# A change to a kernel

A Trainium2 kernel in raw Bass. Each change is traced through the code before it is run; then its result is given, and at the end why.

## The inputs

From the reference program:

~~~python
D_MODEL = 1024
BATCH = 1
SEQ = 128
DEPTH = 4
DEC_BATCH = 1
DEC_SEQ = 512
PAST_LEN = 128
GRID_W = 64
N_MIXERS = 3
N_HEADS = 16
N_KV_HEADS = 4
HEAD_DIM = D_MODEL // N_HEADS
Q_PER_KV = N_HEADS // N_KV_HEADS
QKV_DIM = (N_HEADS + 2 * N_KV_HEADS) * HEAD_DIM
WINDOW = 128
BLOCK = 128
ROPE_THETA = 10000.0
POOL_WINDOWS = (2, 4, 8, 16)
N_POOL_GROUPS = 4
POOL_GROUP_DIM = D_MODEL // N_POOL_GROUPS
N_FFT_GROUPS = 4
FFT_GROUP_DIM = D_MODEL // N_FFT_GROUPS
D_FF = ((8 * D_MODEL // 3 + 127) // 128) * 128
CONV_W = 3
EPS = 1e-6
NEG_INF = -1e30
N_ATTN_LAYERS = (DEPTH + 2) // 3
N_POOL_LAYERS = (DEPTH + 1) // 3
N_FFT_LAYERS = DEPTH // 3
kernel_name = 'hybrid_diffusion_prefix_trunk_step'
_drawn_inputs = setup_inputs
def setup_inputs(seed: int = 0) -> dict:
    key = jax.random.key(seed)
    ks = jax.random.split(key, 24)
    def nrm(k, shape, scale=1.0):
        return jax.random.normal(k, shape, jnp.float32) * scale
    cache_shape = (DEC_BATCH, N_ATTN_LAYERS, PAST_LEN, N_KV_HEADS, HEAD_DIM)
    return {
        'x_prompt': nrm(ks[0], (BATCH, SEQ, D_MODEL)),
        'x_sample': nrm(ks[1], (DEC_BATCH, DEC_SEQ, D_MODEL)),
        'cache_k': nrm(ks[2], cache_shape),
        'cache_v': nrm(ks[3], cache_shape),
        'c': nrm(ks[4], (DEC_BATCH, D_MODEL)),
        'c_ctx': nrm(ks[5], (D_MODEL,)),
        'norm_mix': 1.0 + nrm(ks[6], (DEPTH, D_MODEL), 0.1),
        'norm_ffn': 1.0 + nrm(ks[7], (DEPTH, D_MODEL), 0.1),
        'ada_w': nrm(ks[8], (DEPTH, D_MODEL, 6 * D_MODEL), 0.5 * D_MODEL ** -0.5),
        'ada_b': nrm(ks[9], (DEPTH, 6 * D_MODEL), 0.02),
        'attn_w_qkv': nrm(ks[10], (N_ATTN_LAYERS, D_MODEL, QKV_DIM), D_MODEL ** -0.5),
        'attn_q_norm': 1.0 + nrm(ks[11], (N_ATTN_LAYERS, HEAD_DIM), 0.1),
        'attn_k_norm': 1.0 + nrm(ks[12], (N_ATTN_LAYERS, HEAD_DIM), 0.1),
        'attn_sink': nrm(ks[13], (N_ATTN_LAYERS, N_HEADS)),
        'attn_w_o': nrm(ks[14], (N_ATTN_LAYERS, N_HEADS * HEAD_DIM, D_MODEL), (N_HEADS * HEAD_DIM) ** -0.5),
        'pool_w': nrm(ks[15], (N_POOL_LAYERS, N_POOL_GROUPS, POOL_GROUP_DIM, POOL_GROUP_DIM), POOL_GROUP_DIM ** -0.5),
        'pool_scale': 1.0 + nrm(ks[16], (N_POOL_LAYERS, D_MODEL), 0.1),
        'fnet_w': nrm(ks[17], (N_FFT_LAYERS, D_MODEL, D_MODEL), D_MODEL ** -0.5),
        'ffn_w_in': nrm(ks[18], (DEPTH, D_MODEL, 2 * D_FF), D_MODEL ** -0.5),
        'ffn_conv_w': nrm(ks[19], (DEPTH, CONV_W, 2 * D_FF), CONV_W ** -0.5),
        'ffn_conv_b': nrm(ks[20], (DEPTH, 2 * D_FF), 0.02),
        'ffn_w_out': nrm(ks[21], (DEPTH, D_FF, D_MODEL), D_FF ** -0.5),
    }
def setup_inputs(seed=0):
    import zlib
    import numpy as np
    out = dict(_drawn_inputs(seed))
    spreads = {}
    factors = {'cache_k': 3.174, 'attn_q_norm': 8.0, 'attn_sink': 8.0, 'ffn_conv_b': 5.079}
    for name, (base, spread) in spreads.items():
        noise = np.random.default_rng([zlib.crc32(name.encode()), seed]).standard_normal(out[name].shape)
        drawn = base * np.exp(spread * noise) if base else spread * noise
        out[name] = __import__('jax').numpy.asarray(drawn.astype(out[name].dtype))
    for name, factor in factors.items():
        out[name] = (out[name] * factor).astype(out[name].dtype)
    return out
~~~

## The kernel

This version passes the check below. Parts that the changes do not touch are left out, as marked.

~~~python
from contextlib import ExitStack
import numpy as np
import concourse.bass as bass
from concourse import mybir
F32 = mybir.dt.float32
F32R = mybir.dt.float32r
ALU = mybir.AluOpType
ACT = mybir.ActivationFunctionType
P = 128
D = 1024
KT = D // P
LAT, CTX = 512, 128
LAT0, CTX0 = 1, 514
NT = 642
TAIL = 256
MAIN = NT - TAIL
DEPTH = 4
KINDS = ("attn", "pool", "fnet", "attn")
HD = 64
NHEADS = 16
FCH = 258
FEVEN = FCH + CTX
ONE_BANKS = (7, 0, 1, 2, 3)
# ... lines 24 to 27 left out
AW = 256
NCH = 6 * D // AW
CT = AW // P
# ... lines 31 to 39 left out
FIRST_CHUNKS = 2 * D // AW
FIRST_PAIRS = FIRST_CHUNKS // 2
FIRST_BATCHES = FIRST_PAIRS + 1
# ... lines 43 to 51 left out
ROW_COLS = 32
SHIFT_AT = (0, CTX0 - 1)
# ... lines 54 to 56 left out
RMS0 = [sum(2 + (2 if k == "attn" else 0) for k in KINDS[:i]) for i in range(DEPTH)]
# ... lines 58 to 71 left out
def build(nc, t):
    with ExitStack() as ctx:
# ... lines 74 to 102 left out
        ident = sb("ident", [P, P])
# ... lines 104 to 135 left out
            qkv = sb("qkv", [P, 12, NT], F32, a)
            v_tok = sb("v_tok", [P, 5, 256], F32, a)
# ... lines 138 to 148 left out
        with ExitStack() as a:
            sb("unused_sums", [P, 12 * NT + 7 * 256 + 3 * LAT + 640 + 4 * 516], F32, a)
            q_sq = sb("q_sq", [P, 4, LAT + CTX], F32, a)
# ... lines 152 to 168 left out
        with ExitStack() as a:
            first_w = [sb(f"first_w{c}", [P, KT, AW], F32, a) for c in range(2, FIRST_CHUNKS)]
        stage_store = sb("stage_store", [P, 64 * 256 + 64])
        assert stage_store is not None and tmp_store is not None
        ps = ctx.enter_context(nc.psum_tensor("ps", [P, 8, 512], F32))
        INV_LAT, INV_CTX = 4, 5
# ... lines 175 to 181 stand in the diff
        shift_low = sem("shift_low")
        shift_put = sem("shift_put")
        shift_done = sem("shift_done")
        shift_added = sem("shift_added")
        conv_in = sem("conv_in")
        stage_in = sem("stage_in")
# ... lines 188 to 196 left out
        sq_made = sem("sq_made")
        sq_added = sem("sq_added")
        sum_done = sem("sum_done")
        heads_summed = sem("heads_summed")
# ... lines 201 to 203 left out
        q_root = sem("q_root")
# ... lines 205 to 210 left out
        qkv_out = sem("qkv_out")
# ... lines 212 to 238 left out
        qk_ready = sem("qk_ready")
        v_turned = sem("v_turned")
        v_ready = sem("v_ready")
        s_done = sem("s_done")
        max_made = sem("max_made")
# ... lines 244 to 277 left out
        def wait_taken(eng, u):
            eng.wait_ge(taken[u % 2], u // 2 + 1)
# ... lines 280 to 287 left out
        def explicit(layer, second):
            return KINDS[layer] in ("pool", "fnet") and not second
# ... lines 290 to 292 left out
        for layer, kind in enumerate(KINDS):
# ... lines 294 to 307 left out
        JOINED = ((LAT0, CTX0 - LAT0, 0), (CTX0, CTX, 1))
        N_SETUP = 7
        STAGE_IN = (5, 5, 5, 10)
        TOKEN_BLOCKS = [LAT0 + P * n for n in range(LAT // P)] + [CTX0]
# ... lines 312 to 314 left out
        SPAN = ((128, 512), (0, 512), (0, 512), (0, 384), (128, 256))
        BLOCKS = ((1, 2, 3), (0, 1, 2, 3), (0, 1, 2, 3), (0, 1, 2), (1,))
# ... lines 317 to 323 left out
        def first_chunk(p):
            return (p + FIRST_PAIRS) % FIRST_CHUNKS
# ... lines 326 to 333 stand in the diff
            return ps[:, 6 + (w % 2 if layer else 0), 0:P]
        block = ctx.enter_context(nc.Block())
        @block.sync
        def _(sp):
            def load_unit(u, par, k, src):
                if not isinstance(u, int) or u >= 2:
                    sp.wait_ge(lo_made, u - 1)
                sp.dma_start(w_raw[par][:, 0:k, :], src).then_inc(raw_in[par], 16)
            def load_units(u0, n):
                for u in range(u0, u0 + n):
                    k, arr, row = units[u]
                    load_unit(u, u % 2, k, arr[row].rearrange("p (k c) -> p k c", k=k))
            def load_chunk(c, par, src):
                if not isinstance(c, int) or c >= 2:
                    sp.wait_ge(ada_mm, c - 1)
                sp.dma_start(ada_w[par][:], src).then_inc(ada_in[par], 16)
# ... lines 350 to 443 left out
        def _(pool):
            pool.memset(ones[:], 1.0).then_inc(setup_done, 1)
            pool.memset(eps[:], EPS).then_inc(setup_done, 1)
            pool.memset(eps_wide[:], EPS * HD).then_inc(setup_done, 1)
# ... lines 448 to 456 left out
            for layer in range(DEPTH):
                for second in (False, True):
                    m = 2 * layer + second
                    for kk in range(1, KT if m else 1):
# ... lines 461 to 467 stand in the diff
                        else:
                            pool.tensor_tensor(sq_sum[:], sq_sum[:], sq[kk % 2][:], ALU.add).then_inc(sq_added, 1)
                    if KINDS[layer] == "attn" and not second:
                        a = layer // 3
# ... lines 472 to 482 stand in the diff
                                pool.wait_ge(t_done, 2 * (w - 2))
                            pool.wait_ge(q_root, 2 * a + tile // 4 + 1)
                            pool.tensor_tensor(prob[w % 3][:, :, end:end + 1].rearrange("p h c -> p (h c)"),
                                               sink[:, a, head:head + 5:4], q_rms[:, tile, nb, :],
                                               ALU.mult).then_inc(sink_put, 1)
        @block.tensor
        def _(pe):
            def products(par, kk, b, first, last, plain=False):
                main, wide = ps[:, 2 * par, 0:MAIN], ps[:, 2 * par + 1, :]
                wh, wl = w_hi[par][:, kk, :], w_lo[par][:, kk, :]
                if plain:
                    for n, (w, part) in enumerate(((wh, 0), (wh, 1), (wl, 0))):
                        pe.matmul(main, w, b[:, part, 0:MAIN], start=(first and n == 0), stop=(last and n == 2))
                        mm = pe.matmul(wide[:, 0:TAIL], w, b[:, part, MAIN:NT], start=(first and n == 0),
                                       stop=(last and n == 2))
                    return mm
                pe.matmul(main, wh, b[:, 0, 0:MAIN], start=first, stop=False)
                pe.matmul(main, wh, b[:, 1, 0:MAIN], start=False, stop=False)
                pe.matmul(wide, wh, b[:, :, MAIN:NT], start=first, stop=last, skip_group_check=True)
# ... lines 502 to 514 stand in the diff
                    if frees and kk < k - 1:
                        mm.then_inc(h_free, 1)
                mm.then_inc(unit_done, 1)
            def first_units(u, layer, second):
# ... lines 519 to 522 left out
                unit(u, 0, KT, h_tiles, made, u // 2, lambda: sum_squares(layer, second), 6)
# ... lines 524 to 526 left out
            def h_tiles(kk):
# ... lines 528 to 530 left out
            def first_tile(s, kk):
# ... lines 532 to 534 left out
                mm = products(s, kk, h_tiles(kk), kk == 0, kk == KT - 1)
                if kk == KT - 1:
                    mm.then_inc(unit_done, 1)
# ... lines 538 to 564 left out
            def keep_warm(n, out, tile=None):
                tile = ident[:] if tile is None else tile
                for _ in range(n):
                    pe.matmul(out, tile, tile, start=True, stop=True)
# ... lines 569 to 584 left out
            def sum_heads(layer, i):
                a = layer // 3
                pe.wait_ge(sq_made, SQ0[layer] + KT + i + 1)
                pe.wait_ge(rstd_made, 2 * layer + 1)
                if i:
                    pe.wait_ge(qk_normed, 2 * a + 1)
                block_sums(sq[i % 2], two_heads[:, 0:2], 2).then_inc(heads_summed, 1)
# ... lines 592 to 603 left out
            def turn_queries(layer, b):
                pe.wait_ge(q_rooted, 2 * (layer // 3) + b + 1)
                for tb in range(5):
                    out = ps[:, INV_LAT, tb * P:(tb + 1) * P] if tb < 4 else ps[:, INV_CTX, 0:P]
                    mm = pe.transpose(out, sq[b][:, tb * P:(tb + 1) * P], ident[:])
                mm.then_inc(q_turned, 1)
            def turn_heads(layer, i):
                turn_back(RMS0[layer] + 1 + i, 2)
            def chunk_turn(c):
                return c // 2 if c < 2 else c // 2 - (FIRST_CHUNKS - 2) // 2
# ... lines 614 to 663 left out
            keep_warm(3, ps[:, 7, 3 * P:4 * P])
            shift_products(1)
            pe.wait_ge(shift_put, 1)
            for layer, kind in enumerate(KINDS):
                u0 = UNIT0[layer]
                if explicit(layer, False):
                    sum_squares(layer, False)
                    turn_back(rms_base(layer, False))
                    keep_warm(IDLE_TILES[kind], ps[:, 7, 3 * P:4 * P])
                if kind == "attn":
# ... lines 674 to 711 stand in the diff
                                           start=True, stop=True)
                            if nb < 4:
# ... lines 714 to 725 stand in the diff
                                mm = pe.transpose(ps[:, 4 + hd, b * P:(b + 1) * P],
                                                  prob[w % 3][:, hd, b * P:(b + 1) * P], ident[:])
                            mm.then_inc(t_done, 1)
                    def values(w):
                        nb, tile = WORK[w - w0]
# ... lines 731 to 736 stand in the diff
                                kv = slice(HD * (2 * ga + hd), HD * (2 * ga + hd + 1))
                                own = KEYS[nb][0] <= b * P < KEYS[nb][1]
                                v = v_tok[:, FIRST_KEYS[nb] + b - KEYS[nb][0] // P, kv] if own else cv[:, kv]
                                mm = pe.matmul(out_bank(layer, w)[HD * hd:HD * hd + HD, :], v,
                                               probT[w % 3][hd][:, b * P:(b + 1) * P],
                                               start=(b == BLOCKS[nb][0]), stop=(b == BLOCKS[nb][-1]))
                        mm.then_inc(o_done, 1)
                    def first_output(kk):
                        if kk == 0:
                            pe.wait_ge(lo_made, u0 + 13)
                            pe.wait_ge(max_made, w0 + 39)
                        pe.wait_ge(ol_made, w0 + 4 * KT + kk + 1)
# ... lines 749 to 776 stand in the diff
                    for n in range(13, 20):
                        unit(u0 + n, n % 2, KT, h_tiles, None, (u0 + n) // 2, frees=(n == 19),
                             plain=(n == 19))
                elif kind == "pool":
                    def group_product(n):
# ... lines 782 to 787 left out
                        for tb in range(5):
                            at = TOKEN_BLOCKS[tb]
                            for kk in range(2):
                                mm = pe.matmul(ps[:, 4 + 2 * par + tb // 4, (tb % 4) * P:(tb % 4 + 1) * P],
                                               h_whole[:, 2 * g + kk, at:at + P], ada_w[0][:, n, kk * P:(kk + 1) * P],
                                               start=(kk == 0), stop=(kk == 1))
                        mm.then_inc(z_done, 1)
                    def pooling(n):
# ... lines 796 to 802 left out
                        for tb in range(5):
                            t0, t1 = POOL_SPAN[tb] if tb < 4 else (0, CTX)
                            mm = pe.matmul(ps[:, 2 * par + tb // 4, t0:t1], z[par][:, tb * P:(tb + 1) * P],
# ... lines 806 to 888 left out
        def _(act):
            def split_hi(u, par, k, turn):
                if not isinstance(u, int) or u >= 2:
                    act.wait_ge(unit_done, u - 1)
                act.wait_ge(raw_in[par], turn * 16 + 16)
                act.activation(w_hi[par][:, 0:k, :], w_raw[par][:, 0:k, :], ACT.Copy).then_inc(hi_made, 1)
            def tail_copy(u, par):
                act.wait_ge(unit_done, u + 1)
                act.activation(tail[par][:], ps[:, 2 * par + 1, TAIL:2 * TAIL], ACT.Copy).then_inc(tail_copied, 1)
# ... lines 898 to 900 left out
            def split_next(u, plain=False):
                if plain:
                    no_tail(u)
                else:
                    tail_copy(u, u % 2)
                if u + 2 < len(units):
                    split_hi(u + 2, u % 2, units[u + 2][0], (u + 2) // 2)
# ... lines 908 to 930 left out
            def root(i, done, used, scale, cols):
                act.wait_ge(done, used)
                if i:
                    act.wait_ge(inv_made, i)
                act.activation(rms[:, :, 0:cols],
                               ps[:, INV_CTX, SUMS].rearrange("p (b c) -> p b c", c=2)[:, :, 0:cols], ACT.Sqrt,
                               bias=eps[:, 0:1], scale=scale).then_inc(rms_made, 1)
            def query_rows(a, b):
                act.wait_ge(heads_summed, 4 * a + b + 3)
                act.activation(sq[b][:, 0:LAT], ps[:, INV_LAT, :], ACT.Sqrt, bias=eps_wide[:, 0:1], scale=1.0)
                act.activation(sq[b][:, LAT:LAT + CTX], ps[:, INV_CTX, 0:CTX], ACT.Sqrt, bias=eps_wide[:, 0:1],
                               scale=1.0).then_inc(q_rooted, 1)
            def query_rms(a, b):
                act.wait_ge(q_turned, 2 * a + b + 1)
                act.activation(q_rms[:, 4 * b:4 * b + 4, 0:4, :],
                               ps[:, INV_LAT, :].rearrange("p (b j r) -> p j b r", b=4, j=4)[:, :, :, 0:2], ACT.Copy)
                act.activation(q_rms[:, 4 * b:4 * b + 4, 4, :],
                               ps[:, INV_CTX, 0:P].rearrange("p (j r) -> p j r", j=4)[:, :, 0:2],
                               ACT.Copy).then_inc(q_root, 1)
# ... lines 950 to 1007 left out
            act.wait_ge(ada_done, FIRST_BATCHES)
# ... lines 1009 to 1015 left out
            for layer, kind in enumerate(KINDS):
                u0 = UNIT0[layer]
# ... lines 1018 to 1056 stand in the diff
                        lo, hi = SPAN[nb]
                        act.wait_ge(sink_put, w + 1)
                        act.wait_ge(max_made, w + 1)
                        for hd in range(2):
                            st = stat[:, w % 2, hd, :]
                            act.activation(prob[w % 3][:, hd, lo:hi + 1], prob[w % 3][:, hd, lo:hi + 1], ACT.Exp,
                                           bias=st[:, 1:2], scale=q_scale[:, tile, nb, hd:hd + 1],
                                           accum_out=st[:, 2:3]).then_inc(exp_made, 1)
                    def turned(w):
                        nb, _ = WORK[w - w0]
                        b0, b1 = BLOCKS[nb][0] * P, (BLOCKS[nb][-1] + 1) * P
                        if w - w0 >= 3:
                            act.wait_ge(o_done, w - 2)
                        for hd in range(2):
# ... lines 1071 to 1090 stand in the diff
                        for n in (2 * g, 2 * g + 1):
                            act.wait_ge(z_done, n + 1)
# ... lines 1093 to 1102 left out
                if kind == "fnet":
# ... lines 1104 to 1106 left out
                    def ab_highs(g):
                        if g >= 2:
                            act.wait_ge(two_done, 3 * (g - 1))
                        for tb in range(5):
                            act.wait_ge(one_done, 5 * g + tb + 1)
                            act.activation(ab_hi[g % 2][:, tb, :] if tb < 4 else ab_ctx[g % 2][:],
                                           ps[:, ONE_BANKS[tb], 0:FCH], ACT.Copy).then_inc(ab_high, 1)
# ... lines 1114 to 1228 left out
        def _(dve):
            own = Chain(dve, dve_own)
            def split_lo(u, par, k):
                dve.wait_ge(hi_made, u + 1)
                dve.tensor_tensor(w_lo[par][:, 0:k, :], w_raw[par][:, 0:k, :], w_hi[par][:, 0:k, :].bitcast(F32),
                                  ALU.subtract).then_inc(lo_made, 1)
            def split_next(u):
                if u + 2 < len(units):
                    split_lo(u + 2, u % 2, units[u + 2][0])
# ... lines 1238 to 1335 left out
            def add_square(layer, second, kk=KT - 1):
                dve.wait_ge(sq_made, sq_base(layer, second) + kk + 1)
                if layer or second or kk > 1:
                    dve.wait_ge(sq_added, (KT - 1) * (2 * layer + second) + kk - 1)
                dve.tensor_tensor(sq_sum[:], sq_sum[:], sq[kk % 2][:], ALU.add).then_inc(sq_added, 1)
            def norm(layer, second, first=0):
                m = 2 * layer + second
                r = rms_base(layer, second)
                if KINDS[layer] == "pool" and second:
                    add_square(layer, True)
                if first == 0:
# ... lines 1347 to 1354 stand in the diff
                    split_tables(range(4))
                dve.wait_ge(inv_turned, r + 1)
                dve.tensor_copy(rstd[:, LAT0:LAT0 + LAT], ps[:, INV_LAT, :])
                dve.tensor_copy(rstd[:, CTX0:CTX0 + CTX], ps[:, INV_CTX, 0:CTX]).then_inc(rstd_made, 1)
# ... lines 1359 to 1401 left out
            def rescale(u, par):
                dve.wait_ge(unit_done, u + 1)
                dve.tensor_tensor(scaled[par][:, 0:MAIN], ps[:, 2 * par, 0:MAIN], rstd[:, 0:MAIN], ALU.mult)
                add_tails(u, par)
                dve.tensor_tensor(scaled[par][:, MAIN:NT], tail[par][:], rstd[:, MAIN:NT],
                                  ALU.mult).then_inc(taken[par], 1)
            def add_shift(u):
                wait_taken(dve, u)
                dve.wait_ge(shift_done, u + 1)
                own.link(dve.tensor_copy(scaled[u][:, SHIFTS], shift_bank(u)[:, 0:2]))
                dve.tensor_tensor(scaled[u][:, SHIFTS], shift_bank(u)[:, 2:4], scaled[u][:, SHIFTS],
                                  ALU.add).then_inc(shift_added, 1)
# ... lines 1414 to 1470 left out
            for layer, kind in enumerate(KINDS):
# ... lines 1472 to 1480 left out
                if kind == "attn":
                    a = layer // 3
                    r0 = RMS0[layer] + 1
                    dve.wait_ge(stage_in, 16 * STAGE_IN[layer])
                    def rotate(i):
                        n = K0 + i
                        dve.wait_ge(inv_turned, r0 + i + 1)
                        dve.wait_ge(qkv_out, 12 * a + n + 1)
# ... lines 1489 to 1496 left out
                    def turn_pairs(lat):
# ... lines 1498 to 1500 left out
                        dve.tensor_tensor(lat, lat, swapped[:], ALU.add).then_inc(qk_ready, 1)
                    def query_tables():
                        dve.wait_ge(qk_ready, 10 * a + 2)
                        dve.tensor_scalar(rope_cos[:], rope_cos[:], head_gain[:, a, 0:1], None, ALU.mult)
                        dve.tensor_scalar(rope_sin[:], rope_sin[:], head_gain[:, a, 2:3], None,
                                          ALU.mult).then_inc(rope_made, 1)
                        dve.wait_ge(rope_made, a + 1)
                    def query(tile):
                        n = Q0 + tile
# ... lines 1510 to 1515 stand in the diff
                        dve.wait_ge(q_root, 2 * a + b + 1)
                        dve.reciprocal(q_scale[:, now, :, :], q_rms[:, now, :, :]).then_inc(q_inv, 1)
# ... lines 1518 to 1560 stand in the diff
                        if w - w0 < KT:
                            dve.wait_ge(q_scaled, 2 * a + tile // 4 + 1)
                        own.link(dve.tensor_tensor(st[:, :, 1], st[:, :, 0], neg_scale[:, tile, nb, :], ALU.mult))
                        dve.tensor_tensor(st[:, :, 1], st[:, :, 1], neg_sink[:, a, head:head + 5:4],
                                          ALU.min).then_inc(max_made, 1)
                    def normed(w):
                        nb, _ = WORK[w - w0]
                        lo, hi = SPAN[nb]
                        dve.wait_ge(exp_made, 2 * w + 2)
                        st = stat[:, w % 2, :, :]
                        own.link(dve.reciprocal(st[:, :, 5:6], st[:, :, 2:3]))
                        for hd in range(2):
                            dve.tensor_scalar(prob[w % 3][:, hd, lo:hi], prob[w % 3][:, hd, lo:hi],
                                              st[:, hd, 5:6], None, ALU.mult).then_inc(p_ready, 1)
                    def out_lo(w):
                        nb, tile = WORK[w - w0]
                        cols = slice(TOKEN_BLOCKS[nb], TOKEN_BLOCKS[nb] + P)
# ... lines 1578 to 1597 stand in the diff
                    mixed(u0 + 12, layer, gate)
                else:
                    if kind == "fnet":
                        def ab_lows(g):
                            if g >= 2:
                                dve.wait_ge(two_done, 3 * (g - 1))
                            for tb in range(4):
                                dve.wait_ge(ab_high, 5 * g + tb + 1)
                                dve.tensor_tensor(ab_lo[g % 2][:, tb, :], ps[:, ONE_BANKS[tb], 0:FCH],
                                                  ab_hi[g % 2][:, tb, :].bitcast(F32),
# ... lines 1608 to 1783 left out
def lay_out(i):
    def token_columns(lat, ctx_rows):
        out = np.zeros((P, KT, NT), np.float32)
        for rows, at in ((lat, LAT0), (ctx_rows, CTX0)):
# ... lines 1788 to 1801 left out
    cond[:, :, ROW_COLS - 2] = i["c"][0].reshape(KT, P).T
# ... lines 1803 to 1809 stand in the diff
    conv = column(conv)[:, :, :, pairs].transpose(0, 1, 3, 2).reshape(P, DEPTH * 2 * FT, 4)
    partner = np.arange(P) // 32 * 32 + (np.arange(P) + 16) % 32
# ... lines 1812 to 1814 left out
    slot = np.arange(P)
    mirrored = np.concatenate([np.concatenate([slot, np.where(slot == 0, P, 2 * P - slot)]) + 2 * P * g for g in range(4)])
# ... lines 1817 to 1854 left out
~~~

## The check

Each version is built for the chip and then run in the instruction-level simulator with its race detector on. The run must end, and the outputs must be finite and agree with the reference within bounds. A version can fail by a data race, a semaphore race, a deadlock, NaN or inf, wrong values, a read of memory that it has not written, or a refusal by the build. The simulator fills memory that was never written with NaN and refuses most reads of bytes that still belong to an earlier tile.

## Change 1, to the kernel above

~~~diff
--- before.py
+++ after.py
@@ -175,7 +175,7 @@
         SUMS = slice(256, 266)
         ADA_APART = ps[:, 6, 0:AW], ps[:, 7, 0:CT * ROW_COLS]
         ADA_SHARED = ps[:, 7, 0:AW], ps[:, 7, AW:AW + CT * ROW_COLS]
-        Q0, K0, V0 = 4, 2, 0
+        Q0, K0, V0 = 2, 0, 10
         const_in = sem("const_in")
         x_in = [sem(f"x_in{n}") for n in range(len(X_PARTS))]
         shift_high = sem("shift_high")
@@ -326,8 +326,10 @@
         def x_part(kk):
             return next(n for n, (_, end) in enumerate(X_PARTS) if kk < end)
         def chunk_of_work(layer, w):
-            c = FIRST_CHUNKS + (w if w < 2 else w // 2)
-            return c if layer == 0 and (w < 2 or w % 2 == 0 and w >= 4) and c < NCH else None
+            c = FIRST_CHUNKS + (w - 3 if w < 5 else w // 2 - 1)
+            return c if layer == 0 and (w in (3, 4) or w % 2 == 0 and w >= 6) and c < NCH else None
+        def score_bank(i):
+            return INV_LAT if i == 1 else 2 * (i % 2)
         def shift_bank(s):
             return ps[:, 6 + s, 0:4]
         def out_bank(layer, w):
@@ -461,7 +463,7 @@
                         pool.wait_ge(sq_made, sq_base(layer, second) + kk + 1)
                         if kk > 1:
                             pool.wait_ge(sq_added, (KT - 1) * m + kk - 1)
-                        if kk == KT - 1 and not explicit(layer, second):
+                        if second and kk == KT - 1:
                             continue
                         if kk == KT - 1 and explicit(layer, second):
                             pool.sem_inc(sq_added, 1)
@@ -472,11 +474,12 @@
                         w0 = 40 * a
                         if layer == 0:
                             pool.wait_ge(const_in, 16 * len(CONSTS))
-                        pool.wait_ge(qkv_out, 12 * (a + 1))
                         for w in range(w0, w0 + 40):
                             nb, tile = WORK[w - w0]
                             end = SPAN[nb][1]
                             head = 8 * (tile // 4) + tile % 4
+                            if w - w0 == 2:
+                                pool.wait_ge(qkv_out, 12 * (a + 1))
                             if w - w0 >= 3:
                                 pool.wait_ge(exp_made, 2 * (w - 2))
                             if end < 512:
@@ -502,13 +505,16 @@
                 pe.matmul(main, wl, b[:, 0, 0:MAIN], start=False, stop=last)
                 return pe.matmul(wide[:, 0:TAIL], wl, b[:, 0, MAIN:NT], start=False, stop=last,
                                  skip_group_check=True)
-            def unit(u, par, k, rhs, ready=None, prior=None, middle=None, at=None, frees=False, plain=False):
+            def unit(u, par, k, rhs, ready=None, prior=None, middle=None, at=None, frees=False, plain=False,
+                     between=None):
                 pe.wait_ge(lo_made, u + 1)
                 if prior is None or not isinstance(prior, int) or prior > 0:
                     pe.wait_ge(taken[par], prior)
                 for kk in range(k):
                     if middle and kk == (k // 2 if at is None else at):
                         middle()
+                    if between and kk in between:
+                        between[kk]()
                     if ready:
                         ready(kk)
                     mm = products(par, kk, rhs(kk), kk == 0, kk == k - 1, plain)
@@ -674,38 +680,23 @@
                     a = layer // 3
                     if layer:
                         first_units(u0, layer, False)
-                    for n in range(2, 12):
-                        unit(u0 + n, n % 2, KT, h_tiles, None, (u0 + n) // 2,
-                             {3: lambda: sum_heads(layer, 0), 4: lambda: sum_heads(layer, 1),
-                              8: lambda: sum_queries(layer, 0), 9: lambda: turn_queries(layer, 0)}.get(n),
-                             {8: KT - 1, 9: 5}.get(n))
-                        if n in (3, 4):
-                            turn_heads(layer, n - 3)
-                        if n in (5, 8):
-                            v = (n - 5) // 3
-                            pe.wait_ge(qkv_out, 12 * a + v + 1)
-                            if v or a:
-                                pe.wait_ge(v_ready, 2 * a + v)
-                            for tb in range(5):
-                                at = TOKEN_BLOCKS[tb]
-                                mm = pe.transpose(ps[:, 6 + tb // 4, (tb % 4) * P:(tb % 4 + 1) * P],
-                                                  qkv[:, V0 + v, at:at + P], ident[:])
-                            mm.then_inc(v_turned, 1)
-                    pe.wait_ge(v_ready, 2 * (a + 1))
-                    pe.wait_ge(stage_in, 16 * STAGE_IN[layer])
                     w0 = 40 * a
                     def scores(w):
                         nb, tile = WORK[w - w0]
                         ga = tile // 4
-                        if w - w0 >= 2:
+                        if w == w0:
+                            pe.wait_ge(stage_in, 16 * STAGE_IN[layer])
+                        if w - w0 in (0, 3):
+                            wait_taken(pe, u0 + (11 if w > w0 else 10))
+                        elif w == w0 + 1:
+                            pe.wait_ge(q_root, 2 * (a + 1))
+                        else:
                             pe.wait_ge(max_made, w - 1)
-                        if w - w0 < 2:
-                            wait_taken(pe, u0 + 10 + w - w0)
                         pe.wait_ge(qk_ready, 10 * a + tile + 3)
                         for hd in range(2):
                             rows = slice(HD * hd, HD * hd + HD)
                             q = qkv[rows, Q0 + tile, TOKEN_BLOCKS[nb]:TOKEN_BLOCKS[nb] + P]
-                            out = ps[:, 2 * (w % 2) + hd, :]
+                            out = ps[:, score_bank(w - w0) + hd, :]
                             lo, hi = KEYS[nb]
                             first = TOKEN_BLOCKS[FIRST_KEYS[nb]]
                             mm = pe.matmul(out[:, lo:hi], q, qkv[rows, K0 + ga, first:first + hi - lo],
@@ -714,12 +705,30 @@
                                 mm = pe.matmul(out[:, CACHED[nb]:CACHED[nb] + P], q, ck[rows, ga, :],
                                                start=True, stop=True)
                             mm.then_inc(s_done, 1)
+                    def turn_values(v):
+                        pe.wait_ge(qkv_out, 12 * a + V0 + v + 1)
+                        if v or a:
+                            pe.wait_ge(v_ready, 2 * a + v)
+                        for tb in range(5):
+                            at = TOKEN_BLOCKS[tb]
+                            mm = pe.transpose(ps[:, 6 + tb // 4, (tb % 4) * P:(tb % 4 + 1) * P],
+                                              qkv[:, V0 + v, at:at + P], ident[:])
+                        mm.then_inc(v_turned, 1)
+                    places = {2: {6: lambda: sum_heads(layer, 0)}, 3: {4: lambda: sum_heads(layer, 1)},
+                              6: {7: lambda: sum_queries(layer, 0)}, 7: {5: lambda: turn_queries(layer, 0)},
+                              10: {7: lambda: sum_queries(layer, 1)},
+                              11: {1: lambda: turn_queries(layer, 1), 4: lambda: scores(w0),
+                                   6: lambda: scores(w0 + 1)}}
+                    for n in range(2, 12):
+                        unit(u0 + n, n % 2, KT, h_tiles, None, (u0 + n) // 2, between=places.get(n))
+                        if n in (2, 3):
+                            turn_heads(layer, n - 2)
                     def turn(w):
                         nb, _ = WORK[w - w0]
                         for hd in range(2):
                             pe.wait_ge(p_ready, 2 * w + hd + 1)
                             if w == w0:
-                                pe.wait_ge(q_root, 2 * (a + 1))
+                                pe.wait_ge(max_made, w0 + 2)
                             if w - w0 >= 1:
                                 pe.wait_ge(pt_made, 2 * (w - 1) + hd + 1)
                             for b in BLOCKS[nb]:
@@ -731,6 +740,8 @@
                         ga = tile // 4
                         if w - w0 >= 2 or (w > w0 and layer == 0):
                             pe.wait_ge(ol_made, w - 1 if layer else w)
+                        if w == w0:
+                            pe.wait_ge(v_ready, 2 * (a + 1))
                         pe.wait_ge(pt_made, 2 * w + 2)
                         for b in BLOCKS[nb]:
                             for hd in range(2):
@@ -749,28 +760,25 @@
                         mm = products(0, kk, h_tiles(kk), kk == 0, kk == KT - 1)
                         if kk == KT - 1:
                             mm.then_inc(unit_done, 1)
-                    scores(w0)
-                    for w in range(w0, w0 + 43):
+                    scores(w0 + 2)
+                    keep_warm(3, ps[:, 7, 3 * P:4 * P])
+                    turn_values(0)
+                    turn(w0)
+                    scores(w0 + 3)
+                    turn(w0 + 1)
+                    pe.wait_ge(v_ready, 2 * a + 1)
+                    keep_warm(2, ps[:, 7, 3 * P:4 * P])
+                    turn_values(1)
+                    for w in range(w0 + 3, w0 + 43):
                         if w + 1 < w0 + 40:
                             scores(w + 1)
+                        values(w - 3)
+                        if w - w0 <= 40:
+                            turn(w - 1)
                         c = chunk_of_work(layer, w)
-                        if w == w0:
-                            keep_warm(3, ps[:, 7, 3 * P:4 * P])
-                            sum_queries(layer, 1)
-                            keep_warm(8 if c is None else 3, ps[:, 6, 3 * P:4 * P])
-                        if w == w0 + 1:
-                            keep_warm(14 if c is None else 8, ps[:, 6, 3 * P:4 * P])
-                        if c is not None and w - w0 < 2:
+                        if c is not None:
                             ada_multiply(FIRST_BATCHES, c - FIRST_CHUNKS, c % 2, chunk_turn(c), ADA_SHARED)
-                        if w == w0:
-                            turn_queries(layer, 1)
-                        if w - w0 >= 3:
-                            values(w - 3)
-                        if 1 <= w - w0 <= 40:
-                            turn(w - 1)
-                        if c is not None and w - w0 >= 2:
-                            ada_multiply(FIRST_BATCHES, c - FIRST_CHUNKS, c % 2, chunk_turn(c), ADA_SHARED)
-                        if layer == 0 and w == 34:
+                        if layer == 0 and w == 36:
                             ada_turn(FIRST_BATCHES, ADA_SHARED)
                         for kk in FIRST_OUTPUT.get(w - w0, ()):
                             first_output(kk)
@@ -1018,39 +1026,6 @@
                 norm(layer, False, KT if layer == 0 else 0 if explicit(layer, False) else KT - 1)
                 if kind == "attn":
                     a = layer // 3
-                    for n in range(12):
-                        i = n - K0
-                        if i in (1, 2):
-                            root(RMS0[layer] + i, heads_summed, 4 * a + i, 1.0 / HD, 2)
-                        elif n == 9:
-                            query_rows(a, 0)
-                        elif n == 10:
-                            query_rms(a, 0)
-                        if u0 + n < 2:
-                            act.wait_ge(shift_done, u0 + n + 1)
-                            split_hi(u0 + n + 2, n, KT, 1)
-                        else:
-                            split_next(u0 + n)
-                        wait_taken(act, u0 + n)
-                        if u0 + n < 2:
-                            act.wait_ge(shift_added, u0 + n + 1)
-                        if i >= 6:
-                            act.wait_ge(heads_summed, 4 * a + 3)
-                        elif i in (0, 1) and layer:
-                            act.wait_ge(sq_added, (KT - 1) * (2 * layer + 1))
-                        for at, nn, cnd in JOINED:
-                            src, bias = scaled[n % 2][:, at:at + nn], scaled[n % 2][:, SHIFT_AT[cnd]:SHIFT_AT[cnd] + 1]
-                            if i in (0, 1):
-                                op = act.activation(sq[i % 2][:, at:at + nn], src, ACT.Square, bias=bias)
-                            elif i >= 2:
-                                m, to = (CTX, LAT) if cnd else (LAT, 0)
-                                op = act.activation(q_sq[:, (i - 2) % 4, to:to + m], scaled[n % 2][:, at:at + m],
-                                                    ACT.Square, bias=bias)
-                            if i >= 0 and cnd:
-                                op.then_inc(sq_made, 1)
-                            op = act.activation(qkv[:, n, at:at + nn], src, ACT.Identity, bias=bias)
-                        op.then_inc(qkv_out, 1)
-                    query_rows(a, 1)
                     w0 = 40 * a
                     def exps(w):
                         nb, tile = WORK[w - w0]
@@ -1071,20 +1046,58 @@
                             act.wait_ge(t_done, 2 * w + hd + 1)
                             act.activation(probT[w % 3][hd][:, b0:b1], ps[:, 4 + hd, b0:b1],
                                            ACT.Copy).then_inc(pt_made, 1)
+                    for n in range(12):
+                        if n in (2, 3):
+                            root(RMS0[layer] + n - 1, heads_summed, 4 * a + n - 1, 1.0 / HD, 2)
+                        elif n in (7, 10):
+                            query_rows(a, n // 10)
+                        elif n == 8:
+                            query_rms(a, 0)
+                        if u0 + n < 2:
+                            act.wait_ge(shift_done, u0 + n + 1)
+                            split_hi(u0 + n + 2, n, KT, 1)
+                        elif n < 11:
+                            split_next(u0 + n)
+                        else:
+                            exps(w0)
+                            tail_copy(u0 + n, 1)
+                            exps(w0 + 1)
+                            turned(w0)
+                        if n == 10:
+                            query_rms(a, 1)
+                        wait_taken(act, u0 + n)
+                        if u0 + n < 2:
+                            act.wait_ge(shift_added, u0 + n + 1)
+                        if 6 <= n < V0:
+                            act.wait_ge(heads_summed, 4 * a + 3)
+                        elif n < Q0 and layer:
+                            act.wait_ge(sq_added, (KT - 1) * (2 * layer + 1))
+                        for at, nn, cnd in JOINED:
+                            src, bias = scaled[n % 2][:, at:at + nn], scaled[n % 2][:, SHIFT_AT[cnd]:SHIFT_AT[cnd] + 1]
+                            if n < Q0:
+                                op = act.activation(sq[n % 2][:, at:at + nn], src, ACT.Square, bias=bias)
+                            elif n < V0:
+                                m, to = (CTX, LAT) if cnd else (LAT, 0)
+                                op = act.activation(q_sq[:, (n - Q0) % 4, to:to + m], scaled[n % 2][:, at:at + m],
+                                                    ACT.Square, bias=bias)
+                            if n < V0 and cnd:
+                                op.then_inc(sq_made, 1)
+                            op = act.activation(qkv[:, n, at:at + nn], src, ACT.Identity, bias=bias)
+                        op.then_inc(qkv_out, 1)
                     def out_hi(w):
                         nb, tile = WORK[w - w0]
                         act.wait_ge(o_done, w + 1)
                         act.activation(h_hi[:, tile, TOKEN_BLOCKS[nb]:TOKEN_BLOCKS[nb] + P],
                                        out_bank(layer, w), ACT.Copy).then_inc(oh_made, 1)
-                    for w in range(w0, w0 + 43):
+                    for w in range(w0 + 2, w0 + 43):
                         if w < w0 + 40:
                             exps(w)
-                        if w == w0:
-                            query_rms(a, 1)
                         if w - w0 >= 3:
                             out_hi(w - 3)
-                        if 1 <= w - w0 <= 40:
+                        if w - w0 <= 40:
                             turned(w - 1)
+                        if w - w0 == 20:
+                            split_hi(u0 + 13, 1, KT, (u0 + 13) // 2)
                 if kind == "pool":
                     shifted(layer, range(4))
                     for g in range(4):
@@ -1347,8 +1360,6 @@
                     gain(layer, second)
                 if not explicit(layer, second):
                     gained_low(layer, second, range(first, KT))
-                if m and not explicit(layer, second) and not second:
-                    add_square(layer, False)
                 if m:
                     invert(r, 1)
                 if KINDS[layer] == "fnet" and not second:
@@ -1510,6 +1521,7 @@
                         dve.wait_ge(qkv_out, 12 * a + n + 1)
                         prompt = qkv[:, n, CTX0:CTX0 + CTX]
                         dve.tensor_scalar(prompt, prompt, head_gain[:, a, 0:1], None, ALU.mult)
+                        dve.wait_ge(qk_ready, 10 * a + tile + 2)
                         turn_pairs(qkv[:, n, LAT0:LAT0 + LAT])
                     def query_scales(b):
                         now = slice(4 * b, 4 * b + 4)
@@ -1518,43 +1530,20 @@
                         dve.wait_ge(q_inv, 2 * a + b + 1)
                         dve.tensor_scalar(neg_scale[:, now, :, :], q_scale[:, now, :, :], -1.0, None,
                                           ALU.mult).then_inc(q_scaled, 1)
-                    for n in range(12):
-                        if n >= 2:
-                            dve.wait_ge(qkv_out, 12 * a + n - 1)
-                        if n in (3, 4):
-                            invert(r0 + n - 3, 2)
-                        if n in (6, 9):
-                            v = (n - 6) // 3
-                            dve.wait_ge(v_turned, 2 * a + v + 1)
-                            dve.tensor_copy(v_tok[:, 0:4, v * P:(v + 1) * P],
-                                            ps[:, 6, :].rearrange("p (b c) -> p b c", b=4))
-                            dve.tensor_copy(v_tok[:, 4, v * P:(v + 1) * P], ps[:, 7, 0:P]).then_inc(v_ready, 1)
-                        if u0 + n:
-                            rescale(u0 + n, n % 2)
-                        if u0 + n == 1:
-                            add_shift(0)
-                            add_shift(1)
-                        split_next(u0 + n)
-                        if n in (3, 4):
-                            rotate(n - 3)
-                        if n == 4:
-                            query_tables()
-                        if n == 11:
-                            query_scales(0)
-                        if n > 4:
-                            query(n - 5)
                     w0 = 40 * a
                     def masked(w):
                         nb, tile = WORK[w - w0]
                         ga, r = tile // 4, tile % 4
                         lo, hi = SPAN[nb]
+                        if w - w0 == 2:
+                            dve.wait_ge(qkv_out, 12 * (a + 1))
                         if w - w0 >= 3:
                             dve.wait_ge(t_done, 2 * (w - 2))
                         for hd in range(2):
                             dve.wait_ge(s_done, 2 * w + hd + 1)
                             st = stat[:, w % 2, hd, :]
                             own.link(dve.tensor_tensor_reduce(
-                                out=prob[w % 3][:, hd, lo:hi], in0=ps[:, 2 * (w % 2) + hd, lo:hi],
+                                out=prob[w % 3][:, hd, lo:hi], in0=ps[:, score_bank(w - w0) + hd, lo:hi],
                                 in1=band[:, (0 if nb == 3 else P) + lo:(0 if nb == 3 else P) + hi], scale=1.0, scalar=-3e38, op0=ALU.add, op1=ALU.max,
                                 accum_out=st[:, 0:1]))
                         st, head = stat[:, w % 2, :, :], 8 * ga + r
@@ -1578,20 +1567,52 @@
                         dve.wait_ge(oh_made, w + 1)
                         dve.tensor_tensor(h_lo[:, tile, cols], out_bank(layer, w),
                                           h_hi[:, tile, cols].bitcast(F32), ALU.subtract).then_inc(ol_made, 1)
-                    for w in range(w0, w0 + 44):
+                    def value_copies(v):
+                        dve.wait_ge(v_turned, 2 * a + v + 1)
+                        dve.tensor_copy(v_tok[:, 0:4, v * P:(v + 1) * P],
+                                        ps[:, 6, :].rearrange("p (b c) -> p b c", b=4))
+                        dve.tensor_copy(v_tok[:, 4, v * P:(v + 1) * P], ps[:, 7, 0:P]).then_inc(v_ready, 1)
+                    for n in range(11):
+                        if n >= 2:
+                            dve.wait_ge(qkv_out, 12 * a + n - 1)
+                        if n in (2, 3):
+                            invert(r0 + n - 2, 2)
+                        if u0 + n:
+                            rescale(u0 + n, n % 2)
+                        if u0 + n == 1:
+                            add_shift(0)
+                            add_shift(1)
+                        split_next(u0 + n)
+                        if n in (2, 3):
+                            rotate(n - 2)
+                        if n == 3:
+                            query_tables()
+                        if n == 9:
+                            query_scales(0)
+                        for tile in {8: (4, 5), 9: (6, 7)}.get(n, (n - 4,) if 4 <= n < 8 else ()):
+                            query(tile)
+                    masked(w0)
+                    masked(w0 + 1)
+                    normed(w0)
+                    dve.wait_ge(qkv_out, 12 * a + 10)
+                    rescale(u0 + 11, 1)
+                    normed(w0 + 1)
+                    value_copies(0)
+                    masked(w0 + 2)
+                    value_copies(1)
+                    query_scales(1)
+                    for w in range(w0 + 3, w0 + 44):
                         if w < w0 + 40:
                             masked(w)
-                        if w == w0:
-                            query(KT - 1)
-                        if 1 <= w - w0 <= 40:
+                        if w - w0 <= 40:
                             normed(w - 1)
-                        if w - w0 == 2:
-                            query_scales(1)
+                        if w - w0 == 20:
+                            split_lo(u0 + 13, 1, KT)
                         if w - w0 >= 4:
                             out_lo(w - 4)
-                        if layer == 0 and w == 33:
+                        if layer == 0 and w == 35:
                             ada_copy(FIRST_BATCHES, NCH, ADA_SHARED)
-                        if layer == 0 and w == 35:
+                        if layer == 0 and w == 37:
                             ada_add(FIRST_BATCHES, 0, FIRST_CHUNKS, NCH - FIRST_CHUNKS, ADA_SHARED)
                     if layer == 0:
                         dve.wait_ge(ada_done, FIRST_BATCHES + 1)
@@ -1803,7 +1824,7 @@
     cond[:, :, ROW_COLS - 1] = i["c_ctx"].reshape(KT, P).T
     heads = [8 * (tl // 4) + 4 * hd + tl % 4 for tl in range(KT) for hd in range(2)]
     qcols = np.concatenate([np.arange(HD * h, HD * h + HD) for h in heads])
-    cols = np.concatenate([np.arange(D + 256, D + 512), np.arange(D, D + 256), qcols])
+    cols = np.concatenate([np.arange(D, D + 256), qcols, np.arange(D + 256, D + 512)])
     pairs = [n for j in range(FT) for n in (j, FT + j)]
     w_in = unit_rows(i["ffn_w_in"], KT).reshape(DEPTH, 2 * FT, P, KT * P)[:, pairs].reshape(-1, P, KT * P)
     conv = np.concatenate([i["ffn_conv_w"], i["ffn_conv_b"][:, None]], 1)
~~~

### Trace

1. Hunks in order.
- Slots become K 0-1, Q 2-9, V 10-11.
- `chunk_of_work` starts at w=3; `score_bank` is new.
- Pool skips kk=7 only when `second`; its `qkv_out` wait moves to w=2.
- `unit` gains `between`. PE puts scores(w0) and scores(w0+1) inside unit 11 and turns V afterwards. `turn` and `values` get new waits; `ada_turn` moves to 36.
- ACT merges exps(0), exps(1) and turned(0) into n=11 and defers `split_hi(u0+13)` to w=20.
- DVE drops `add_square(layer, False)`, reorders its loop, adds a `qk_ready` wait, defers `split_lo(u0+13)`, and moves the ada copy and add to 35 and 37.
- `lay_out` reorders `cols`.

2. Column order. `cols` is now K (D..D+256), eight Q tiles, then V (D+256..D+512). This matches `Q0, K0, V0 = 2, 0, 10`, and `turn_values` reads `qkv[:, V0 + v]`. Squares are still made for K0, K1, Q0..Q7, so the `sq_made` indices keep their meaning.

3. `sq_added`. Does every add still happen once? For m=0 the pool range is empty. For layer 3, m=6, pool now adds kk=7 after waiting for 42+6=48, reaching 49; the DVE add for that case is gone. ACT's K squares wait `(KT - 1) * (2 * layer + 1)` = 49, so sq[1] is read before it is overwritten. Explicit first norms still use `sem_inc`, and `second` still leaves the add to DVE. The count is preserved.

4. K statistics. sum_heads(0) runs in unit 2 at kk=6, after ACT n=0. ACT root at n=2 waits heads_summed 4a+1, and DVE inverts at n=2 before rescale. turn_heads(0) follows unit 2 and rotate(0) waits `inv_turned`. sum_heads(1), in unit 3 at kk=4, needs qk_normed 2a+1 from rotate(0), which needs nothing from unit 3. No cycle arises. In layer 0, K squares at n=0 overwrite sq without an sq_added wait, but `wait_taken` puts them after a rescale that uses the finished rstd.

5. Query statistics. sum_queries(0) in unit 6 at kk=7 needs ACT n=2..5. ACT n=6 first waits unit 6, then `heads_summed` 4a+3 before reusing q_sq slot 0. query_rows(0) at n=7 precedes turn_queries(0) in unit 7 at kk=5; query_rms(0) is at n=8. sum_queries(1), in unit 10 at kk=7, needs ACT n=9, which needs units through 9. query_rows(1) at n=10 feeds turn_queries(1) in unit 11 at kk=1, and query_rms(1) follows split_next at n=10. Its own PSUM waits are in omitted lines that did not change.

6. DVE queries. At n=4..7 tile n-4 needs qkv_out n-1, already awaited. At n=8 tile 5 needs 8, from ACT n=7. At n=9 tile 7 needs 10, from ACT n=9, which needs taken of unit 9, issued earlier in that iteration. The added `qk_ready` wait is 10a+tile+2: tile 0 waits 2, tile 7 waits 9. All precede their own increments.

7. PSUM of early scores. Unit 11 owns banks 2 and 3. scores(0) uses banks 0 and 1 after taken of unit 10. scores(1) uses banks 4 and 5 after `q_root` 2(a+1), when ACT has read both query turns. scores(2) uses 0 and 1 after max_made w0+1. scores(3) uses 2 and 3 after taken of unit 11; that rescale follows tail_copy. scores(4) waits max_made 3, so masked(2) has read bank 0; scores(5) waits 4, covering banks 2 and 3. turn(0) writes 4 and 5 only after `pe.wait_ge(max_made, w0 + 2)`, thus after masked(1). The Trainium skill's PSUM page makes an overlap of two engines in one bank and quadrant an error, and these waits exclude it.

8. Does the unit 11 hand-off deadlock? PE kk=4 needs unit 10 taken; DVE n=10 gives it. kk=6 needs ACT n=10, which needs only kk=1. DVE masked(0), masked(1) follow. ACT n=11 does exps(0), tail_copy, exps(1); pool has put sinks 0 and 1 from q_root 2a+1. DVE normed(0) then rescale(11). PE does scores(2), turn_values(0) (qkv_out 11, ACT n=10), and turn(0). ACT turned(0) then finishes n=11, releasing qkv_out 12 for pool w=2, masked(2) and turn_values(1). PE scores(3) has taken. value_copies(0) precedes masked(2), and value_copies(1) follows. The chain advances.

9. Reuse of prob and q_sq. `unused_sums` skips 12·NT + 7·256 + 3·LAT + 640 + 4·516 columns. The printed shapes fit qkv, v_tok, ck and cv, tables, band and two score buffers, so q_sq begins behind them. Some allocations are left out. prob[2] is written by pool and DVE after qkv_out 12(a+1), which follows query_rms(a,1) on ACT and hence the PE reads. turned(0) writes probT after t_done, also after those reads. h_hi is first rewritten after values(0), after unit 11.

10. Steady state. stat[0] is rewritten by masked(2) after normed(0), whose exp wait covers ACT's read. masked(3) waits t_done 2. PE iteration 3: scores(4), values(0) after v_ready and pt_made 2, turn(2). values(1) in layer 0 waits ol_made 1; DVE gives it at iteration 4 after normed(3), whose scores and exps already exist. query_scales(1) precedes masked(3), no later than the old order served.

11. Values and ada on bank 7. The first chunk is issued at w=3 after values(0), whose `v_ready` wait means value_copies(1) has read bank 7. keep_warm(2) waits v_ready 2a+1. Chunks: w=3→8, w=4→9, w=6→10, w=32→23, all sixteen. Copy at 35, turn at 36, add at 37: PE 36 needs DVE iterations through 36, never 37.

12. Deferred split. Unit 12's split is still made at n=10. Unit 13 gets hi_made and lo_made at w=20, before PE needs 14. Could sync hold a needed load behind lo_made u0+14? Load 15 now waits until w=20, and the order of sync's chunk loads is in lines left out; nothing printed shows a stall.

13. The riskiest new access is scores(1) into banks 4 and 5 inside unit 11, closed by `pe.wait_ge(q_root, 2 * (a + 1))` before and by `max_made, w0 + 2` after. The residual doubt is the unseen sync order. The version is expected to pass.

Verdict before the run: it passes the check (chance of passing: 76 in 100).

### Result

The version deadlocked.

~~~text
DeadlockException: Deadlock detected!
simulate(): machine quiescent with 8 timeline(s) still parked — deadlock:
  Core 0: ACT waits for PE, PE waits for DVE, DVE waits for ACT.
  The program has branches, so an instruction said to be still to come may never run.
  Core 0: ACT is stuck at I-12088 (Activation, kernel.py:1090): o_done (Sem181) is 17 and must be >= 18. PE I-2704 (Matmult, kernel.py:751) would add 1, but comes 8 instructions after I-2696, where PE is stuck; 62 more instructions would add to it.
  Core 0: PE is stuck at I-2696 (EventSemaphore, just before kernel.py:751): ol_made (Sem183) is 16 and must be >= 17. DVE I-16754 (TensorTensor, kernel.py:1568) would add 1, but comes 1 instruction after I-16752, where DVE is stuck; 63 more instructions would add to it.
  Core 0: DVE is stuck at I-16752 (TensorTensor, kernel.py:1246): hi_made (Sem113) is 13 and must be >= 14. ACT I-12096 (Activation, kernel.py:902) would add 1, but comes 5 instructions after I-12088, where ACT is stuck; 152 more instructions would add to it.
  Core 0: SP is stuck at I-133 (DMACopy, kernel.py:351): ada_mm (Sem163) is 17 and must be >= 18. PE I-2725 (Matmult, kernel.py:633) would add 1, but comes 26 instructions after I-2696, where PE is stuck; 6 more instructions would add to it.
  Core 0: PL is stuck at I-1019 (EventSemaphore, just before kernel.py:488): exp_made (Sem176) is 42 and must be >= 44. ACT I-12099 (Activation, kernel.py:1037) would add 1, but comes 7 instructions after I-12088, where ACT is stuck
~~~

## Trying a fix

In layer 0, at iteration 20, ACT waits in `out_hi(17)` for `o_done` 18, which `values(17)` on PE would give. PE waits at the start of `values(17)` for `ol_made` 17, which `out_lo(16)` would give. DVE waits in `split_lo(u0 + 13, 1, KT)` for `hi_made` 14, and that call stands before `out_lo(w - 4)`. ACT's `split_hi(u0 + 13, ...)` stands after `out_hi(w - 3)`, so the ring is closed by the deferred split that change 1 placed at w=20. SP waits for the `ada_mm` of PE's iteration 20, and pool for a later `exp_made`; both only follow. A repair must let `out_lo(16)` run before DVE waits for the split. Moving DVE's call below it does this, and ACT's order stays. No other printed place defers a split.

~~~diff
--- before.py
+++ after.py
@@ -1607,8 +1607,8 @@
                         if w - w0 <= 40:
                             normed(w - 1)
+                        if w - w0 >= 4:
+                            out_lo(w - 4)
                         if w - w0 == 20:
                             split_lo(u0 + 13, 1, KT)
-                        if w - w0 >= 4:
-                            out_lo(w - 4)
                         if layer == 0 and w == 35:
                             ada_copy(FIRST_BATCHES, NCH, ADA_SHARED)
~~~

`out_lo(16)` needs only `out_hi(16)` from ACT iteration 19. It frees `values(17)`, then `out_hi(17)`; `turned(19)` needs `turn(19)`, whose `normed(19)` precedes the split on DVE. ACT then reaches `split_hi`, so `hi_made` 14 arrives. Layer 3 waits for one `ol_made` less and stays safe. No count or buffer changes. The risk is a second fault behind this one, in the ada steps at 35 to 37, the left-out sync order or layer 3, which the run has not reached. Chance of passing: 82 in 100.

The patched version failed with a data race.

~~~text
RaceCondition: Single-core race (core 0)
WRITE(scaled0) without proper synchronization with prior op WRITE(prob2) which is Pool instruction #91, but this WRITE is only synchronized with Pool instructions through #89.
Prior Instruction I-1201 :  PL TensorTensor wait:S[q_root]>=3 out=[dt.float32@prob2_set+512:[[1032, 128], [516, 2]]] in=[dt.float32@sink_set+17:[[32, 128], [4, 2]], dt.float32@q_rms_set+10:[[80, 128], [1, 2]]] op=AluOpType.mult  update:S[sink_put]++1
Current Instruction I-21249 : DVE TensorTensor wait:S[tail_added]>=217 out=[dt.float32@scaled0_set+386:[[642, 128], [1, 256]]] in=[dt.float32@tail0_set:[[256, 128], [1, 256]], dt.float32@rstd_set+386:[[642, 128], [1, 256]]] op=AluOpType.mult  update:S[taken0]++1
~~~

### A second try, on top of the first

The first fault is gone; a second, which it hid, now shows. `q_root` 3 in the message means layer 3, where `w0` is 40. There `prob[w % 3]` gives w0 slot 1 and w0+1 slot 2. Change 1 moved pool's and DVE's `qkv_out` 12(a+1) waits to w0+2, the first user of slot 2 only in layer 0, so pool's sink for w=41 writes `prob2` after `q_root` 3, from ACT n=8. The reported DVE write of `scaled0`, whose bytes overlap it, is likely `rescale(u0 + 8, 0)`. An earlier wait in `masked(w0 + 1)` would deadlock, as it precedes `rescale(u0 + 11, 1)`, on which `qkv_out` 12(a+1) depends. The repair must give both early scores slots 0 and 1 in each layer, so every `prob` and `probT` index counts from `w0`.

~~~diff
--- before.py
+++ after.py
@@ -486,5 +486,5 @@
                                 pool.wait_ge(t_done, 2 * (w - 2))
                             pool.wait_ge(q_root, 2 * a + tile // 4 + 1)
-                            pool.tensor_tensor(prob[w % 3][:, :, end:end + 1].rearrange("p h c -> p (h c)"),
+                            pool.tensor_tensor(prob[(w - w0) % 3][:, :, end:end + 1].rearrange("p h c -> p (h c)"),
                                                sink[:, a, head:head + 5:4], q_rms[:, tile, nb, :],
                                                ALU.mult).then_inc(sink_put, 1)
@@ -734,5 +734,5 @@
                             for b in BLOCKS[nb]:
                                 mm = pe.transpose(ps[:, 4 + hd, b * P:(b + 1) * P],
-                                                  prob[w % 3][:, hd, b * P:(b + 1) * P], ident[:])
+                                                  prob[(w - w0) % 3][:, hd, b * P:(b + 1) * P], ident[:])
                             mm.then_inc(t_done, 1)
                     def values(w):
@@ -750,5 +750,5 @@
                                 v = v_tok[:, FIRST_KEYS[nb] + b - KEYS[nb][0] // P, kv] if own else cv[:, kv]
                                 mm = pe.matmul(out_bank(layer, w)[HD * hd:HD * hd + HD, :], v,
-                                               probT[w % 3][hd][:, b * P:(b + 1) * P],
+                                               probT[(w - w0) % 3][hd][:, b * P:(b + 1) * P],
                                                start=(b == BLOCKS[nb][0]), stop=(b == BLOCKS[nb][-1]))
                         mm.then_inc(o_done, 1)
@@ -1035,5 +1035,6 @@
                         for hd in range(2):
                             st = stat[:, w % 2, hd, :]
-                            act.activation(prob[w % 3][:, hd, lo:hi + 1], prob[w % 3][:, hd, lo:hi + 1], ACT.Exp,
+                            act.activation(prob[(w - w0) % 3][:, hd, lo:hi + 1],
+                                           prob[(w - w0) % 3][:, hd, lo:hi + 1], ACT.Exp,
                                            bias=st[:, 1:2], scale=q_scale[:, tile, nb, hd:hd + 1],
                                            accum_out=st[:, 2:3]).then_inc(exp_made, 1)
@@ -1045,5 +1046,5 @@
                         for hd in range(2):
                             act.wait_ge(t_done, 2 * w + hd + 1)
-                            act.activation(probT[w % 3][hd][:, b0:b1], ps[:, 4 + hd, b0:b1],
+                            act.activation(probT[(w - w0) % 3][hd][:, b0:b1], ps[:, 4 + hd, b0:b1],
                                            ACT.Copy).then_inc(pt_made, 1)
                     for n in range(12):
@@ -1544,5 +1545,5 @@
                             st = stat[:, w % 2, hd, :]
                             own.link(dve.tensor_tensor_reduce(
-                                out=prob[w % 3][:, hd, lo:hi], in0=ps[:, score_bank(w - w0) + hd, lo:hi],
+                                out=prob[(w - w0) % 3][:, hd, lo:hi], in0=ps[:, score_bank(w - w0) + hd, lo:hi],
                                 in1=band[:, (0 if nb == 3 else P) + lo:(0 if nb == 3 else P) + hi], scale=1.0, scalar=-3e38, op0=ALU.add, op1=ALU.max,
                                 accum_out=st[:, 0:1]))
@@ -1560,5 +1561,5 @@
                         own.link(dve.reciprocal(st[:, :, 5:6], st[:, :, 2:3]))
                         for hd in range(2):
-                            dve.tensor_scalar(prob[w % 3][:, hd, lo:hi], prob[w % 3][:, hd, lo:hi],
+                            dve.tensor_scalar(prob[(w - w0) % 3][:, hd, lo:hi], prob[(w - w0) % 3][:, hd, lo:hi],
                                               st[:, hd, 5:6], None, ALU.mult).then_inc(p_ready, 1)
                     def out_lo(w):
~~~

Layer 3 then uses the slots in layer 0's order, and the run got through layer 0 without a report. Slot 2 is first written at w0+2, behind the `qkv_out` waits. Reuse within a layer stays three items apart, so `exp_made`, `t_done` and `o_done` still cover it, and no count changes. The remaining risk is a left-out user of these buffers, or a fault in the rest of layer 3, where `values` waits for a different `ol_made`. Chance of passing: 86 in 100.

The patched version passed the check.

The run confirms both cures in the simulator; the patched version was not run on a chip. The patch cures the faults, adds no wait and gives up no overlap. The second try says change 1 "moved pool's and DVE's" `qkv_out` waits: only pool's was moved, and the one in `masked` is new. The two sentences that say what a repair must do claim too much. The first ring would also open if ACT ran its `split_hi` before `out_hi(17)`, as far as the printed lines show. For the second fault a wait for a count below 12(a+1) was not tried, and the left-out layout decides whether one would do. That `rescale(u0 + 8, 0)` was the racing write rests on left-out lines. No run tested the seven index hunks one by one.

## Why change 1 failed

Each engine's queue is in order, so a wait also holds back everything behind it. Before the change both halves of unit 13's split came at n=11, ahead of the attention loops on ACT and DVE, so no attention step stood in front of either. The rule comes from the code's counts. The Trainium skill's hang page lists unsatisfiable semaphore waits as a cause, so a chip would hang too (not run).

The second fault has its own rule: a wait that guards reused bytes has to stand before their first user in each layer. A guard for slot 2 placed at `w - w0 == 2` and a slot chosen by `w % 3` agree only where w0 is a multiple of three. Before the change pool waited for `qkv_out` 12(a+1) before its loop. DVE waited for the same count in `query(KT - 1)`, which ran at w0 after `masked(w0)`, and so ahead of `masked(w0 + 1)`. Slot 2 is the first slot in neither layer, so both waits came before its first user.

The trace in hindsight. Step 12 passes over the deadlock: "Unit 13 gets hi_made and lo_made at w=20, before PE needs 14." It asked only who needs the split later and which load it delays. It never asked what stands beside the added calls on each engine.

Step 10 checked `ol_made` only for values(1). Its own pattern, that DVE's iteration w+3 gives what values(w) needs in PE's iteration w+3, was not carried to 20.

Step 9 is also false: "prob[2] is written by pool and DVE after qkv_out 12(a+1)". That holds for w0 = 0 and was not recounted for w0 = 40. The `t_done` wait under `if end < 512:` does not stand before this write, whose `end` is 512 (`prob2_set+512`). Had it stood there it would have asked for 78, which layer 0 had already met. The step looked for an overlap with q_sq, while the run named `scaled0`. With the slots counted from w0 the statement holds in both layers, and the patched version passes.

To carry over. When a paired producer and consumer are inserted into two engines' pipelined loops, list what each engine does before and after its insertion, and follow every wait there round all engines with the real counts of each layer. Recount buffer slots chosen by a global index in each layer too.
